# A change to a kernel

A Trainium2 kernel in Tile for eight cores. Each change is traced through the code before it is run; then its result is given, and at the end why.

## The inputs

From the reference program:

~~~python
D_MODEL = 1024
BATCH = 1
SEQ = 2048
DEPTH = 1
D_MIX = 2 * D_MODEL
D_POOL = D_MIX // 2
D_MLSTM = D_MIX - D_POOL
POOL_WINDOWS = (2, 4, 8, 16)
N_POOL_GROUPS = len(POOL_WINDOWS)
POOL_GROUP_DIM = D_POOL // N_POOL_GROUPS
N_HEADS = 4
HEAD_DIM = D_MLSTM // N_HEADS
QKV_BLOCK = 4
N_QKV_BLOCKS = D_MLSTM // QKV_BLOCK
CONV_WIDTH = 5
CHUNK = 128
N_DIRS = 2
EPS = 1e-6
NEG_INF = -1e30
kernel_name = "hymba_pool_mlstm_bidir_block"
_drawn_inputs = setup_float32
def setup_float32(seed: int = 0) -> dict:
    key = jax.random.key(0)
    ks = jax.random.split(key, 20)
    nrm = jax.random.normal
    f32 = jnp.float32
    x = nrm(ks[0], (BATCH, SEQ, D_MODEL), f32)
    norm_in_g = 1.0 + 0.1 * nrm(ks[1], (DEPTH, D_MODEL), f32)
    w_in = nrm(ks[2], (DEPTH, D_MODEL, 2 * D_MIX), f32) * D_MODEL ** -0.5
    pool_w = nrm(ks[3], (DEPTH, N_POOL_GROUPS, POOL_GROUP_DIM, POOL_GROUP_DIM), f32) * POOL_GROUP_DIM ** -0.5
    pool_scale = 1.0 + 0.1 * nrm(ks[4], (DEPTH, D_POOL), f32)
    conv_w = nrm(ks[5], (DEPTH, CONV_WIDTH, D_MLSTM), f32) * CONV_WIDTH ** -0.5
    conv_b = 0.01 * nrm(ks[6], (DEPTH, D_MLSTM), f32)
    w_q = nrm(ks[7], (DEPTH, N_QKV_BLOCKS, QKV_BLOCK, QKV_BLOCK), f32) * QKV_BLOCK ** -0.5
    w_k = nrm(ks[8], (DEPTH, N_QKV_BLOCKS, QKV_BLOCK, QKV_BLOCK), f32) * QKV_BLOCK ** -0.5
    w_v = nrm(ks[9], (DEPTH, N_QKV_BLOCKS, QKV_BLOCK, QKV_BLOCK), f32) * QKV_BLOCK ** -0.5
    w_gates = nrm(ks[10], (DEPTH, N_DIRS, 3 * D_MLSTM, 2 * N_HEADS), f32) * (3 * D_MLSTM) ** -0.5
    b_i = 0.1 * nrm(ks[11], (DEPTH, N_DIRS, N_HEADS), f32)
    b_f = jnp.linspace(3.0, 6.0, N_HEADS, dtype=f32) + 0.1 * nrm(ks[12], (DEPTH, N_DIRS, N_HEADS), f32)
    b_gates = jnp.concatenate([b_i, b_f], axis=-1)
    mh_norm_w = 1.0 + 0.1 * nrm(ks[13], (DEPTH, D_MLSTM), f32)
    skip_w = 1.0 + 0.1 * nrm(ks[14], (DEPTH, D_MLSTM), f32)
    w_out = nrm(ks[15], (DEPTH, D_MIX, D_MODEL), f32) * D_MIX ** -0.5
    norm_out_g = 1.0 + 0.1 * nrm(ks[16], (D_MODEL,), f32)
    return {"x": x, "norm_in_g": norm_in_g, "w_in": w_in, "pool_w": pool_w, "pool_scale": pool_scale,
            "conv_w": conv_w, "conv_b": conv_b, "w_q": w_q, "w_k": w_k, "w_v": w_v,
            "w_gates": w_gates, "b_gates": b_gates, "mh_norm_w": mh_norm_w, "skip_w": skip_w,
            "w_out": w_out, "norm_out_g": norm_out_g}
def setup_float32(seed=0):
    import zlib
    import numpy as np
    out = dict(_drawn_inputs(seed))
    spreads = {}
    factors = {'conv_b': 4.176}
    for name, (base, spread) in spreads.items():
        noise = np.random.default_rng([zlib.crc32(name.encode()), seed]).standard_normal(out[name].shape)
        drawn = base * np.exp(spread * noise) if base else spread * noise
        out[name] = __import__('jax').numpy.asarray(drawn.astype(out[name].dtype))
    for name, factor in factors.items():
        out[name] = (out[name] * factor).astype(out[name].dtype)
    return out
def setup_inputs():
    return {k: jnp.asarray(v).astype(jnp.bfloat16) for k, v in setup_float32(0).items()}
~~~

## The kernel

This version passes the check below.

~~~python
import concourse.tile as tile
from concourse import mybir, bass
from concourse.libnrt import (
    PhysicalAddress,
    get_dma_mask_from_physical,
    logical_to_physical_core_id,
)
from concourse.kernels.custom_comms.operand import DstId, remote_transfer
BF = mybir.dt.bfloat16
F32 = mybir.dt.float32
AF = mybir.ActivationFunctionType
OP = mybir.AluOpType
ET = mybir.EngineType
AX = mybir.AxisListType
WINDOWS = (2, 4, 8, 16)
EPS = 1e-6
NW = 9
POOL0, POOLZ, MX0, MZ0 = 0, 1024, 2048, 3072
def input_shard_spec():
    return {}
def ROW(j):
    return 32 * (j // 4) + j % 4
def _phys(arm):
    base = arm.logical - arm.logical % 8
    return [
        logical_to_physical_core_id(base + r, arm.node_id_4, trn_type="TRN2")
        for r in range(8)
    ]
def _masks(src, ph):
    taken, res = 0, [0] * 8
    order = sorted(
        range(8), key=lambda r: bin(get_dma_mask_from_physical(src, ph[r])).count("1")
    )
    for r in order:
        free = get_dma_mask_from_physical(src, ph[r]) & ~taken
        m = sum(1 << e for e in [e for e in range(16) if free >> e & 1][:2])
        assert bin(m).count("1") == 2
        taken |= m
        res[r] = m
    return res
def _to(ph, r):
    pa = PhysicalAddress.from_phys(ph[r])
    return [DstId(rid=pa.rid, pnc=pa.pnc)]
def kernel(tc, ins, outs):
    nc = tc.nc
    with (
        tc.sbuf_pool(name="sb", bufs=1) as sb,
        tc.sbuf_pool(name="rot", bufs=2) as rot,
        tc.psum_pool(name="ps", bufs=1) as ps,
    ):
        def T(shape, dt, name, tag=None):
            return sb.tile(shape, dt, name=name, tag=tag or name)
        scg = T([36, 8, 2], F32, "scg")
        Cr = [T([128, 8, 258], BF, f"Cr{k}") for k in range(2)]
        Cin = [T([128, 8, 258], BF, f"Cin{k}") for k in range(2)]
        gth = nc.dram_tensor("gth", (8, 2, 128, 1024), BF, kind="Internal")
        pid = nc.partition_id()
        with tc.collective(
            replica_groups=[list(range(8))],
            shared_outs=[scg[:], Cr[0][:], Cr[1][:], Cin[0][:], Cin[1][:], gth[:]],
            sems=8,
        ) as cc:
            with tc.manual_schedule(
                engines={ET.PE, ET.Activation, ET.DVE, ET.Pool, ET.SP}
            ):
                _body(tc, ins, outs[0], pid, sb, rot, ps, T, scg, Cr, Cin, gth, cc)
def _body(tc, ins, out, pid, sb, rot, ps, T, scg, Cr, Cin, gth, cc):
    nc = tc.nc
    V, S, G, PE = nc.vector, nc.scalar, nc.gpsimd, nc.tensor
    x = ins["x"][0]
    def mm_ps(name):
        return ps.tile([128, 512], F32, name=name, tag="mm", bufs=4)
    def p2_ps(name):
        return ps.tile([128, 2, 512], F32, name=name, tag="p2", bufs=2)
    S.preload_act_table_set("natural_log_exp_and_others")
    xt = T([128, 2, 1024], BF, "xt")
    xh = T([16, 1024], BF, "xh")
    prm = T([56, 128], BF, "prm")
    prm2 = T([24, 128], BF, "prm2")
    w4r = T([24, 512], BF, "w4r")
    wgr = T([48, 1024], BF, "wgr")
    brow = T([1, 4, 32], BF, "brow")
    idf = T([128, 128], F32, "idf")
    V.memset(idf[:], 1.0)
    V.memset(brow[:], 0.0)
    G.affine_select(out=idf[:], in_=idf[:], pattern=[[-1, 128]], compare_op=OP.is_equal,
                    fill=0.0, base=0, channel_multiplier=1)
    f16 = T([16, 8], F32, "f16")
    V.memset(f16[:], 1.0)
    V.memset(f16[0:8, 0:1], 0.0)
    G.affine_select(out=f16[:, 7:8], in_=f16[:, 7:8], pattern=[[0, 1]], compare_op=OP.is_ge,
                    fill=0.0, base=7, channel_multiplier=-1)
    nc.sync.dma_start(xt[:, 0, :], x[bass.ds(pid * 256, 128), :])
    nc.sync.dma_start(xt[:, 1, :], x[bass.ds(pid * 256 + 128, 128), :])
    nc.scalar.dma_start(xh[0:8, :], x[bass.ds((pid * 256 + 2040) % 2048, 8), :])
    nc.scalar.dma_start(xh[8:16, :], x[bass.ds((pid * 256 + 256) % 2048, 8), :])
    nc.sync.dma_start(prm[0:8, :], ins["norm_in_g"][0].rearrange("(a p) -> a p", p=128))
    nc.sync.dma_start(prm[8:48, :], ins["conv_w"][0].rearrange("j (a p) -> (j a) p", p=128))
    G.dma_start(prm[48:56, :], ins["conv_b"][0].rearrange("(a p) -> a p", p=128))
    for i, nm in enumerate(("w_q", "w_k", "w_v")):
        G.dma_start(w4r[8 * i : 8 * i + 8, :], ins[nm][0].rearrange("(a n) i o -> a (n i o)", n=32))
    w_in = ins["w_in"][0].rearrange("(k p) e -> p k e", p=128)
    wi = {}
    def load_wi(base, q):
        t = sb.tile([128, 8, 256], BF, name=f"wi{base}_{q}", tag="w", bufs=NW)
        nc.sync.dma_start(t[:], w_in[:, :, base + q * 256 : base + (q + 1) * 256])
        wi[base, q] = t
    for q in range(4):
        load_wi(MX0, q)
    G.dma_start(wgr[:], ins["w_gates"][0].rearrange("d (a p) g -> (d a) (p g)", p=128))
    G.dma_start(
        brow[:, :, 0:4].rearrange("p (k d) h -> p k d h", k=2),
        ins["b_gates"][:].rearrange("l d (k h) -> l k d h", k=2),
    )
    for i, nm in enumerate(("pool_scale", "mh_norm_w", "skip_w")):
        G.dma_start(prm2[8 * i : 8 * i + 8, :], ins[nm][0].rearrange("(a p) -> a p", p=128))
    for q in range(4):
        load_wi(POOL0, q)
    pw = T([128, 4, 2, 256], BF, "pw")
    nc.sync.dma_start(pw[:], ins["pool_w"][0].rearrange("g (c p) d -> p g c d", p=128))
    for base in (POOLZ, MZ0):
        for q in range(4):
            load_wi(base, q)
    wo = []
    for q in range(8):
        t = sb.tile([128, 2, 1024], BF, name=f"wo{q}", tag="w", bufs=NW)
        nc.sync.dma_start(
            t[:], ins["w_out"][0, q * 256 : (q + 1) * 256].rearrange("(k p) d -> p k d", p=128)
        )
        wo.append(t)
    go1 = T([128, 1024], BF, "go1")
    nc.sync.dma_start(go1[:], ins["norm_out_g"][:].partition_broadcast(128))
    idb = T([128, 128], BF, "idb")
    V.tensor_copy(idb[:], idf[:])
    epst = T([128, 1], F32, "epst")
    V.memset(epst[:], EPS)
    bm = T([128, 128], BF, "bm")
    V.memset(bm[:], 1.0)
    bmv = bm[:].rearrange("p (n o) -> p n o", o=4)
    G.affine_select(out=bmv, in_=bmv, pattern=[[-4, 32], [0, 4]], compare_op=OP.is_ge,
                    fill=0.0, base=0, channel_multiplier=1)
    G.affine_select(out=bmv, in_=bmv, pattern=[[4, 32], [0, 4]], compare_op=OP.is_ge,
                    fill=0.0, base=3, channel_multiplier=-1)
    ss = T([128, 3], F32, "ss")
    rs = T([128, 3], F32, "rs")
    ub = T([128, 2, 1024], BF, "ub", "t_ub")
    uh = T([16, 1024], BF, "uh")
    uT = T([128, 8, 272], BF, "uT")
    S.activation(ub[:, 0, :], xt[:, 0, :], AF.Square, accum_out=ss[:, 0:1])
    V.tensor_tensor_reduce(out=ub[:, 1, :], in0=xt[:, 1, :], in1=xt[:, 1, :], op0=OP.mult, op1=OP.add,
                           scale=1.0, scalar=0.0, accum_out=ss[:, 1:2])
    S.activation(rs[:, 0:1], ss[:, 0:1], AF.Ln, scale=1.0 / 1024, bias=epst[:])
    S.activation(rs[:, 0:1], rs[:, 0:1], AF.Exp, scale=-0.5)
    S.activation(rs[:, 1:2], ss[:, 1:2], AF.Ln, scale=1.0 / 1024, bias=epst[:])
    S.activation(rs[:, 1:2], rs[:, 1:2], AF.Exp, scale=-0.5)
    S.activation(uh[:], xh[:], AF.Square, accum_out=ss[0:16, 2:3])
    S.activation(rs[0:16, 2:3], ss[0:16, 2:3], AF.Ln, scale=1.0 / 1024, bias=epst[0:16, :])
    S.activation(rs[0:16, 2:3], rs[0:16, 2:3], AF.Exp, scale=-0.5)
    t = mm_ps("pct")
    tb = t[:].bitcast(BF)
    PE.transpose(tb[:, 0:56], prm[:], idb[0:56, 0:56])
    pc = T([128, 80], F32, "pc")
    V.tensor_copy(pc[:, 0:56], tb[:, 0:56])
    g_in, cb, psc, mhw, skw = pc[:, 0:8], pc[:, 48:56], pc[:, 56:64], pc[:, 64:72], pc[:, 72:80]
    dg = T([128, 8, 5, 128], BF, "dg", "t_dg")
    cwv = pc[:, 8:48].rearrange("p (j a) -> p a j", a=8)
    for a in range(8):
        G.affine_select(out=dg[:, a], in_=cwv[:, a].unsqueeze(2).broadcast_to([128, 5, 128]),
                        pattern=[[0, 5], [-1, 128]], compare_op=OP.is_equal, fill=0.0, base=0,
                        channel_multiplier=1)
    tr = [mm_ps("ut")[:].bitcast(BF).rearrange("p (a c) -> p a c", a=8) for r in range(2)]
    for r in range(2):
        V.tensor_scalar(ub[:, r, :], xt[:, r, :], rs[:, r : r + 1], None, OP.mult)
        for k in range(8):
            PE.transpose(tr[r][:, k, :], ub[:, r, k * 128 : k * 128 + 128], idb[:])
    V.tensor_tensor(uT[:, :, 8:136], tr[0], g_in.unsqueeze(2).broadcast_to([128, 8, 128]), OP.mult)
    for k in range(8):
        S.activation(uT[:, k, 136:264], tr[1][:, k, :], AF.Copy, scale=g_in[:, k : k + 1])
    S.preload_act_table_set("silu_and_others")
    fl16 = T([16, 1], F32, "fl16")
    V.tensor_copy(fl16[:], f16[:, bass.ds(pid, 1)])
    V.tensor_scalar(uh[:], xh[:], rs[0:16, 2:3], fl16[:], OP.mult, OP.mult)
    t = mm_ps("uht")
    trh = t[:].bitcast(BF)[:, 0:128].rearrange("p (a c) -> p a c", a=8)
    for k in range(8):
        PE.transpose(trh[:, k, :], uh[:, k * 128 : k * 128 + 128], idb[0:16, 0:16])
    gb8 = g_in.unsqueeze(2).broadcast_to([128, 8, 8])
    V.tensor_tensor(uT[:, :, 0:8], trh[:, :, 0:8], gb8, OP.mult)
    V.tensor_tensor(uT[:, :, 264:272], trh[:, :, 8:16], gb8, OP.mult)
    t = mm_ps("w4t")
    tb = t[:].bitcast(BF)
    w4v = w4r[:].rearrange("r (p o) -> r o p", o=4)
    for o in range(4):
        PE.transpose(tb[:, o * 24 : o * 24 + 24], w4v[:, o, :], idb[0:24, 0:24])
    w4 = T([128, 24, 4], BF, "w4")
    V.tensor_copy(w4[:].rearrange("p r o -> p o r"), tb[:, 0:96].rearrange("p (o r) -> p o r", o=4))
    BD = T([128, 3, 8, 128], BF, "BD", "t_bd")
    for i in range(3):
        V.tensor_tensor(
            BD[:, i].rearrange("p r (n o) -> p r n o", o=4),
            w4[:, 8 * i : 8 * i + 8].unsqueeze(2).broadcast_to([128, 8, 32, 4]),
            bmv.unsqueeze(1).broadcast_to([128, 8, 32, 4]),
            OP.mult,
        )
    onesb = T([1, 256], BF, "onesb")
    V.memset(onesb[:], 1.0)
    va = T([128, 2, 4, 258], BF, "va")
    V.memset(va[:, :, :, 256:257], 1.0)
    V.memset(va[:, :, :, 257:258], 0.0)
    Cl = [T([128, 8, 258], BF, f"Cl{k}") for k in range(2)]
    for k in range(2):
        V.memset(Cl[k][:, :, 257:258], 0.0)
    ones = T([36, 256], F32, "ones")
    V.memset(ones[:], 1.0)
    we = T([128, 16, 2, 2, 32], BF, "we", "t_we")
    V.memset(we[:], 0.0)
    mp = T([36, 9], F32, "mp")
    V.memset(mp[:, 0:1], 0.0)
    def proj(base, a, lo, hi):
        t = mm_ps("proj")
        w = wi[base, a // 2]
        for k in range(8):
            PE.matmul(t[:, 0 : hi - lo], lhsT=w[:, k, (a % 2) * 128 : (a % 2) * 128 + 128],
                      rhs=uT[:, k, lo:hi], start=(k == 0), stop=(k == 7))
        return t
    mx = T([128, 8, 260], BF, "mx", "t_mx")
    cT = T([128, 8, 256], BF, "cT")
    qT = T([128, 8, 256], BF, "qT")
    cr = T([128, 2, 1024], BF, "cr", "t_cr")
    BT = T([128, 3, 8, 128], BF, "BT", "t_bt")
    Mw = T([128, 8, 128], BF, "Mw")
    wg = T([128, 24, 2, 8], BF, "wg")
    wef = we[:].rearrange("p s k d h -> p s (k d h)")
    gps = p2_ps("gates")[:, 0, :]
    def mx_tile(a):
        t = proj(MX0, a, 6, 266)
        S.copy(mx[:, a, :], t[:, 0:260])
    def bt_tile(i):
        t = mm_ps("btt")
        tb = t[:].bitcast(BF).rearrange("p (a c) -> p a c", a=8)
        for a in range(8):
            PE.transpose(tb[:, a, :], BD[:, i, a, :], idb[:])
        S.copy(BT[:, i], tb)
    def conv_tile(a):
        t = mm_ps("conv")
        for j in range(5):
            PE.matmul(t[:, 0:256], lhsT=dg[:, a, j, :], rhs=mx[:, a, j : j + 256], start=(j == 0), stop=(j == 4))
        S.activation(cT[:, a, :], t[:, 0:256], AF.Silu, bias=cb[:, a : a + 1])
    def v_tile(a):
        t = mm_ps("vrow")
        for r in range(2):
            PE.matmul(t[:, r * 128 : r * 128 + 128], lhsT=mx[:, a, 2 + r * 128 : 130 + r * 128], rhs=BD[:, 2, a],
                      start=True, stop=True)
        V.tensor_copy(va[:, :, a // 2, (a % 2) * 128 : (a % 2) * 128 + 128],
                      t[:, 0:256].rearrange("p (r c) -> p r c", r=2))
    def c_tile(a):
        t = mm_ps("cq")
        tq = t[:, 256:512]
        PE.matmul(tq, lhsT=Mw[:, a], rhs=cT[:, a, :], start=True, stop=True)
        tb = t[:, 0:128].bitcast(BF).rearrange("p (r c) -> p r c", r=2)
        for r in range(2):
            PE.transpose(tb[:, r, :], cT[:, a, r * 128 : r * 128 + 128], idb[:])
        V.tensor_copy(qT[:, a, :], tq)
        V.tensor_copy(cr[:, :, a * 128 : a * 128 + 128], tb)
        if a == 0:
            PE.matmul(gps[:, 0:256], lhsT=brow[:].rearrange("p q h -> p (q h)"), rhs=onesb[:], start=True,
                      stop=False)
        PE.matmul(gps[:, 0:256], lhsT=wef[:, 8 + a], rhs=mx[:, a, 2:258], start=False, stop=False)
        PE.matmul(gps[:, 0:256], lhsT=wef[:, a], rhs=cT[:, a, :], start=False, stop=(a == 7))
    T1 = T([100, 256], F32, "T1")
    R = T([100, 512], BF, "R")
    G.memset(T1[:], 0.0)
    G.memset(R[:], 0.0)
    sel8 = T([128, 8], F32, "sel8")
    one4 = T([128, 4], F32, "one4")
    ftab = T([128, 2, 8], F32, "ftab")
    flg = T([128, 2], F32, "flg")
    corr = T([128, 4, 2, 8], F32, "corr")
    G.memset(sel8[:], 0.0)
    G.memset(one4[:], 1.0)
    for q in range(4):
        c = 4 * (q % 2)
        G.affine_select(out=sel8[32 * q : 32 * q + 32, c : c + 4], in_=one4[32 * q : 32 * q + 32, :],
                        pattern=[[-1, 4]], compare_op=OP.is_equal, fill=0.0, base=0,
                        channel_multiplier=1)
    G.memset(ftab[:], 1.0)
    G.memset(ftab[:, 0, 0:1], 0.0)
    G.memset(ftab[:, 1, 7:8], 0.0)
    G.tensor_copy(flg[:].unsqueeze(2), ftab[:, :, bass.ds(pid, 1)])
    selown = T([36, 128], F32, "selown")
    cnt = T([128, 2, 24], F32, "cnt")
    G.memset(cnt[:], 1.0)
    G.tensor_scalar(cnt[:, 0, 0:8], cnt[:, 0, 0:8], flg[:, 0:1], None, OP.mult)
    G.tensor_scalar(cnt[:, 1, 16:24], cnt[:, 1, 16:24], flg[:, 1:2], None, OP.mult)
    src, n = cnt, 24
    for g, w in enumerate(WINDOWS):
        h = w // 2
        n -= h
        d = T([128, 2, n], F32, f"cw{g}")
        G.tensor_tensor(d[:], src[:, :, 0:n], src[:, :, h : h + n], OP.add)
        st = 8 - (w - 1) // 2
        G.tensor_copy(corr[:, g, 0, :], d[:, 0, st : st + 8])
        G.tensor_copy(corr[:, g, 1, :], d[:, 1, st : st + 8])
        src = d
    selj = T([100, 8, 128], BF, "selj")
    G.tensor_copy(selj[:], sel8[0:100, :].unsqueeze(2).broadcast_to([100, 8, 128]))
    mx_tile(0)
    bt_tile(0)
    bt_tile(1)
    mx_tile(1)
    conv_tile(0)
    bt_tile(2)
    v_tile(0)
    t = mm_ps("wgt")
    tb = t[:].bitcast(BF)
    wgv = wgr[:].rearrange("r (p g) -> r g p", g=8)
    for g in range(8):
        PE.transpose(tb[:, g * 48 : g * 48 + 48], wgv[:, g, :], idb[0:48, 0:48])
    V.tensor_copy(wg[:].rearrange("p a d g -> p g d a"),
                  tb[:, 0:384].rearrange("p (g d a) -> p g d a", g=8, d=2))
    mx_tile(2)
    conv_tile(1)
    for hf in range(2):
        t = mm_ps("mw")
        for a in range(4):
            PE.matmul(t[:, a * 128 : a * 128 + 128], lhsT=BT[:, 0, 4 * hf + a], rhs=BT[:, 1, 4 * hf + a],
                      start=True, stop=True)
        S.mul(Mw[:, 4 * hf : 4 * hf + 4], t[:].rearrange("p (a c) -> p a c", a=4), 1.0 / 16.0)
    v_tile(1)
    t = mm_ps("wet")
    wgf = wg[:].rearrange("p a d g -> p a (d g)")
    for a in range(8):
        PE.matmul(t[:, a * 16 : a * 16 + 16], lhsT=BT[:, 0, a], rhs=wgf[:, a], start=True, stop=False)
        PE.matmul(t[:, a * 16 : a * 16 + 16], lhsT=BT[:, 1, a], rhs=wgf[:, 8 + a], start=False, stop=True)
    for a in range(8):
        PE.matmul(t[:, 128 + a * 16 : 144 + a * 16], lhsT=BT[:, 2, a], rhs=wgf[:, 16 + a], start=True, stop=True)
    tv = t[:, 0:256].rearrange("p (s d k h) -> p s k d h", s=16, d=2, k=2)
    for d in range(2):
        V.tensor_copy(we[:, :, :, d, 0:4], tv[:, :, :, d, :])
    for a in range(3, 8):
        mx_tile(a)
        conv_tile(a - 1)
        v_tile(a - 1)
        c_tile(a - 3)
    conv_tile(7)
    c_tile(5)
    v_tile(7)
    c_tile(6)
    c_tile(7)
    t = mm_ps("pc2")
    tb = t[:].bitcast(BF)
    PE.transpose(tb[:, 0:24], prm2[:], idb[0:24, 0:24])
    V.tensor_copy(pc[:, 56:80], tb[:, 0:24])
    V.reciprocal(corr[:], corr[:])
    for g, w in enumerate(WINDOWS):
        V.tensor_scalar(corr[:, g], corr[:, g], float(w), None, OP.mult)
    yT = T([128, 16, 256], BF, "yT")
    zp = T([128, 8, 256], BF, "zp", "t_we")
    zm = T([128, 8, 256], BF, "zm", "t_mx")
    pxs = {}
    wins = {}
    def pool_x(g):
        px = rot.tile([128, 2, 272], BF, name="px", tag="px", bufs=4)
        for c in range(2):
            t = proj(POOL0, 2 * g + c, 0, 272)
            S.copy(px[:, c, :], t[:, 0:272])
        pxs[g] = px
    def pool_win(g):
        px = pxs[g]
        src, n = px[:], 272
        for w in WINDOWS[: g + 1]:
            h = w // 2
            n -= h
            d = rot.tile([128, 2, 272], F32, name="win", tag="win", bufs=5)
            G.tensor_tensor(d[:, :, 0:n], src[:, :, 0:n], src[:, :, h : h + n], OP.add)
            src = d[:]
        w = WINDOWS[g]
        st = 8 - (w - 1) // 2
        for e in range(2):
            sl = src[:, :, st + 248 * e : st + 248 * e + 8]
            G.tensor_tensor(sl, sl, corr[:, g, e, :].unsqueeze(1).broadcast_to([128, 2, 8]), OP.mult)
        wins[g] = (src, st)
    def pool_pl(g):
        src, st = wins[g]
        px = pxs[g]
        w = WINDOWS[g]
        pl = rot.tile([128, 2, 256], BF, name="pl", tag="pl", bufs=4)
        V.scalar_tensor_tensor(pl[:], src[:, :, st : st + 256], 1.0 / w, px[:, :, 8:264], OP.mult, OP.subtract)
        return pl
    def pool_z(a):
        t = proj(POOLZ, a, 8, 264)
        S.activation(zp[:, a, :], t[:, 0:256], AF.Silu)
    def pool_mix(g, pl):
        for dt in range(2):
            a = 2 * g + dt
            t = mm_ps("mix")
            for c in range(2):
                PE.matmul(t[:, 0:256], lhsT=pw[:, g, c, dt * 128 : dt * 128 + 128], rhs=pl[:, c, :],
                          start=(c == 0), stop=(c == 1))
            V.scalar_tensor_tensor(yT[:, a, :], t[:, 0:256], psc[:, a : a + 1], zp[:, a, :], OP.mult, OP.mult)
    ab = T([36, 256], F32, "ab")
    lf = T([36, 256], F32, "lf")
    ig = T([36, 256], F32, "ig")
    Fr = T([36, 256], F32, "Fr")
    S.preload_act_table_set("natural_log_exp_and_others")
    S.activation(ab[:], gps[64:100, 0:256], AF.Abs)
    S.activation(ab[:], ab[:], AF.Exp, scale=-1.0)
    S.activation(ab[:], ab[:], AF.Ln, bias=1.0)
    V.tensor_copy(ig[:], gps[0:36, 0:256])
    V.scalar_tensor_tensor(lf[:], gps[64:100, 0:256], 0.0, ab[:], OP.min, OP.subtract)
    def scan2(o, d0, d1, init, op0, op1):
        for lo, hi, rev in ((0, 32, False), (32, 36, True)):
            f = (lambda t: t[lo:hi, ::-1]) if rev else (lambda t: t[lo:hi, :])
            ini = init if isinstance(init, float) else init[lo:hi, :]
            V.tensor_tensor_scan(f(o), f(d0), f(d1), ini, op0, op1)
    scan2(Fr, ones, lf, 0.0, OP.mult, OP.add)
    V.tensor_tensor(T1[0:36, :], ig[:], Fr[:], OP.subtract)
    sc = T([36, 2], F32, "sc")
    ng = T([36, 1], F32, "ng")
    V.tensor_reduce(sc[:, 1:2], T1[0:36, :], AX.X, OP.max)
    V.tensor_scalar(ng[:], sc[:, 1:2], -1.0, None, OP.mult)
    S.activation(T1[64:100, :], T1[0:36, :], AF.Exp, bias=ng[:])
    V.tensor_copy(sc[0:32, 0:1], Fr[0:32, 255:256])
    V.tensor_copy(sc[32:36, 0:1], Fr[32:36, 0:1])
    pool_x(0)
    pool_x(1)
    for arm in tc.SwitchCoreId([ET.Pool], n=256):
        ph = _phys(arm)
        me = arm.logical % 8
        ms = _masks(ph[me], ph)
        cc.remote_dma_fused([
            remote_transfer(dst_ids=_to(ph, r), dma_engine_mask=ms[r], remote_sem=cc.sems[0].sem,
                            src=sc[:], dst=scg[:, me, :])
            for r in range(8)
        ])
    cc.wait_inc(cc.sems[0], 16, acquire=[scg[:]])
    gw = T([128, 2, 100], F32, "gw")
    t = mm_ps("gwt")
    for r in range(2):
        PE.transpose(t[:, r * 100 : r * 100 + 100], T1[:, r * 128 : r * 128 + 128], idf[0:100, 0:100])
    V.tensor_copy(gw[:], t[:, 0:200].rearrange("p (r c) -> p r c", r=2))
    pool_win(0)
    pool_win(1)
    wvs, cls = {}, {}
    def cl_w(j):
        wv = rot.tile([128, 2, 258], BF, name="wv", tag="wv", bufs=9)
        for r in range(2):
            V.tensor_scalar(wv[:, r, :], va[:, r, j % 4, :], gw[:, r, 64 + ROW(j) : 65 + ROW(j)], None, OP.mult)
        wvs[j] = wv
    def cl_mm(j, dt):
        h = j % 4
        if j % 2 == 0:
            cls[0] = p2_ps("cl")
        t = cls[0]
        for r in range(2):
            PE.matmul(t[:, j % 2, 0:257], lhsT=cr[:, r, (2 * h + dt) * 128 : (2 * h + dt) * 128 + 128],
                      rhs=wvs[j][:, r, 0:257], start=(r == 0), stop=(r == 1))
    def cl_out(j, dt):
        (V.tensor_copy if dt and j in (3, 7) else S.copy)(Cl[dt][:, j - 1 : j + 1, 0:257], cls[0][:, :, 0:257])
    def cl_send(dt):
        for arm in tc.SwitchCoreId([ET.Pool], n=256):
            ph = _phys(arm)
            me = arm.logical % 8
            ms = _masks(ph[me], ph)
            cc.remote_dma_fused([
                remote_transfer(dst_ids=_to(ph, o), dma_engine_mask=ms[o], remote_sem=cc.sems[1 + dt].sem,
                                src=Cl[dt][:, o], dst=Cr[dt][:, me if o < 4 else 7 - me, :])
                for o in range(8)
            ])
        cc.wait_inc(cc.sems[1 + dt], 16, acquire=[Cr[dt][:]])
    for j in range(8):
        cl_w(j)
    for dt in range(2):
        for j in range(8):
            cl_mm(j, dt)
            if j % 2:
                cl_out(j, dt)
        cl_send(dt)
    V.tensor_copy(selown[:], sel8[0:36, bass.ds(pid, 1)].broadcast_to([36, 128]))
    scp = T([36, 2, 8], F32, "scp")
    V.tensor_copy(scp[0:32], scg[0:32].rearrange("p s k -> p k s"))
    V.tensor_copy(scp[32:36], scg[32:36, ::-1, :].rearrange("p s k -> p k s"))
    V.tensor_tensor_scan(mp[:, 1:9], scp[:, 1, :], scp[:, 0, :], 0.0, OP.max, OP.add)
    df = T([36, 8], F32, "df")
    dd = T([36, 16], F32, "dd")
    V.tensor_tensor(df[:], scp[:, 0, :], mp[:, 1:9], OP.subtract)
    V.tensor_tensor(dd[:, 0:8], mp[:, 0:8], df[:], OP.add)
    V.tensor_tensor(dd[:, 8:16], scp[:, 1, :], df[:], OP.add)
    wd = T([36, 16], F32, "wd")
    S.activation(wd[:], dd[:], AF.Exp)
    mi = T([36, 1], F32, "mi")
    V.tensor_copy(mi[0:32, :], mp[0:32, bass.ds(pid, 1)])
    V.tensor_copy(mi[32:36, :], mp[32:36, bass.ds(7 - pid, 1)])
    mr = T([36, 256], F32, "mr")
    scan2(mr, lf, ig, mi, OP.add, OP.max)
    Mr = T([36, 256], F32, "Mr")
    V.tensor_tensor(Mr[:], mr[:], Fr[:], OP.subtract)
    S.activation(R[0:36, 256:512], Mr[:], AF.Exp, scale=-1.0, bias=mi[:])
    V.tensor_copy(R[0:36, 0:256], Mr[:])
    V.tensor_tensor(R[64:100, 0:256], Mr[:], R[0:36, 0:256], OP.subtract)
    t = mm_ps("wbem")
    PE.matmul(t[:, 0:16], lhsT=selown[:], rhs=wd[:], start=True, stop=True)
    for r in range(2):
        PE.transpose(t[:, 16 + r * 36 : 52 + r * 36], mr[:, r * 128 : r * 128 + 128], idf[0:36, 0:36])
    wb = T([128, 16], F32, "wb")
    V.tensor_copy(wb[:], t[:, 0:16])
    em = T([128, 2, 36], F32, "em")
    S.activation(em[:], t[:, 16:88].rearrange("p (r c) -> p r c", r=2), AF.Exp, scale=-1.0)
    Pm = T([128, 8, 384], BF, "Pm", "t_bt")
    qs = T([128, 8, 2, 256], BF, "qs", "t_bd")
    def scores(h):
        sp = mm_ps("score")
        for r in range(2):
            for dt in range(2):
                PE.matmul(sp[:, r * 256 : r * 256 + 256], lhsT=cT[:, 2 * h + dt, r * 128 : r * 128 + 128],
                          rhs=qT[:, 2 * h + dt, :], start=(dt == 0), stop=(dt == 1))
        mb = p2_ps("mb")
        for d in range(2):
            PE.matmul(mb[:, d, :], lhsT=selj[:, 4 * d + h, :], rhs=R[:], start=True, stop=True)
        iw = rot.tile([128, 2, 256], BF, name="iw", tag="iw", bufs=2)
        S.copy(iw[:], mb[:, :, 256:512])
        for d in range(2):
            j = 4 * d + h
            D = rot.tile([128, 384], BF, name="D", tag="D", bufs=3)
            if d == 0:
                pieces = ((0, 0, 256, 0), (1, 256, 128, 128))
            else:
                pieces = ((0, 0, 128, 0), (1, 128, 256, 0))
            for r, o, n, t0 in pieces:
                S.activation(D[:, o : o + n], mb[:, d, t0 : t0 + n], AF.Exp, scale=-1.0,
                             bias=gw[:, r, ROW(j) : ROW(j) + 1])
            db = D[:].rearrange("p (b t) -> p b t", t=128)[:, 0:3:2, :]
            sg = 1 if d == 0 else -1
            G.affine_select(out=db, in_=db, pattern=[[0, 2], [sg, 128]], compare_op=OP.is_ge, fill=0.0,
                            base=0, channel_multiplier=-sg)
            V.tensor_tensor(qs[:, j], qT[:, 2 * h : 2 * h + 2, :],
                            iw[:, d].unsqueeze(1).broadcast_to([128, 2, 256]), OP.mult)
            for r, o, n, t0 in pieces:
                V.tensor_tensor(Pm[:, j, o : o + n], sp[:, r * 256 + t0 : r * 256 + t0 + n], D[:, o : o + n], OP.mult)
    Cst = T([128, 2, 8, 258], BF, "Cs", "t_dg")
    Cs = [Cst[:, k] for k in range(2)]
    for k in range(2):
        G.memset(Cs[k][:, 0, :], 0.0)
    def owner(dt):
        prev = None
        cas = {}
        for i in range(1, 7):
            cas[i] = rot.tile([128, 258], F32, name="ca", tag="wv", bufs=9)
            S.activation(cas[i][:], Cr[dt][:, i, :], AF.Copy, scale=wb[:, 8 + i : 9 + i])
        for i in range(7):
            P = rot.tile([128, 258], F32, name="P", tag="wv", bufs=9)
            if prev is None:
                V.tensor_scalar(P[:], Cr[dt][:, 0, :], wb[:, 8:9], None, OP.mult)
            else:
                V.scalar_tensor_tensor(P[:], prev[:], wb[:, i : i + 1], cas[i][:], OP.mult, OP.add)
            G.tensor_copy(Cs[dt][:, i + 1, :], P[:])
            prev = P
        for arm in tc.SwitchCoreId([ET.Pool], n=256):
            ph = _phys(arm)
            me = arm.logical % 8
            ms = _masks(ph[me], ph)
            cc.remote_dma_fused([
                remote_transfer(dst_ids=_to(ph, r), dma_engine_mask=ms[r], remote_sem=cc.sems[3 + dt].sem,
                                src=Cs[dt][:, r if me < 4 else 7 - r, :], dst=Cin[dt][:, me])
                for r in range(8)
            ])
        cc.wait_inc(cc.sems[3 + dt], 16, acquire=[Cin[dt][:]])
    pool_x(2)
    scores(0)
    scores(1)
    pool_x(3)
    owner(0)
    scores(2)
    owner(1)
    scores(3)
    S.preload_act_table_set("silu_and_others")
    pool_win(2)
    pool_win(3)
    for g in range(4):
        pool_z(2 * g)
        pool_z(2 * g + 1)
        pls = pool_pl(g)
        pool_mix(g, pls)
    zw = T([128, 8, 256], BF, "zw")
    ckz = T([128, 8, 256], BF, "ckz", "t_ub")
    for a in range(8):
        t = proj(MZ0, a, 8, 264)
        S.activation(zm[:, a, :], t[:, 0:256], AF.Silu)
        V.tensor_scalar(zw[:, a, :], zm[:, a, :], mhw[:, a : a + 1], None, OP.mult)
        V.scalar_tensor_tensor(ckz[:, a, :], cT[:, a, :], skw[:, a : a + 1], zm[:, a, :], OP.mult, OP.mult)
    S.preload_act_table_set("natural_log_exp_and_others")
    og = T([128, 2, 1024], BF, "og", "t_cr")
    ops = {}
    def oproj(tt, e):
        tl = slice(tt * 128, tt * 128 + 128)
        if tt not in ops:
            ops[tt] = [mm_ps("op"), mm_ps("op")]
            for nn in range(2):
                cs = slice(nn * 512, nn * 512 + 512)
                PE.matmul(ops[tt][nn][:], lhsT=idb[:], rhs=xt[:, tt, cs], start=True, stop=False)
        for nn in range(2):
            cs = slice(nn * 512, nn * 512 + 512)
            PE.matmul(ops[tt][nn][:], lhsT=yT[:, e, tl], rhs=wo[e // 2][:, e % 2, cs], start=False, stop=(e == 15))
    def oproj_nn(tt, nn):
        tl = slice(tt * 128, tt * 128 + 128)
        cs = slice(nn * 512, nn * 512 + 512)
        for e in range(8, 16):
            PE.matmul(ops[tt][nn][:], lhsT=yT[:, e, tl], rhs=wo[e // 2][:, e % 2, cs], start=False, stop=(e == 15))
    def head_mm(tt, h):
        a = p2_ps("acc")
        for d in range(2):
            j = 4 * d + h
            if d == 0:
                blk = [(0, tt * 128)] + ([(1, 256)] if tt == 1 else [])
            else:
                blk = ([(0, 0)] if tt == 0 else []) + [(1, 128 + tt * 128)]
            for i, (r, o) in enumerate(blk):
                PE.matmul(a[:, d, 0:257], lhsT=Pm[:, j, o : o + 128], rhs=va[:, r, h, 0:257],
                          start=(i == 0), stop=False)
            for dt in range(2):
                PE.matmul(a[:, d, 0:257], lhsT=qs[:, j, dt, tt * 128 : tt * 128 + 128], rhs=Cin[dt][:, j, 0:257],
                          start=False, stop=(dt == 1))
        return a
    def head_den(u):
        tt, h = units[u]
        a = accs[u]
        rd = rot.tile([128, 2], F32, name="rd", tag="rd", bufs=4)
        V.tensor_tensor(rd[:], a[:, :, 256], em[:, tt, h : h + 33 : 32], OP.max)
        V.scalar_tensor_tensor(rd[:], a[:, :, 256], -1.0, rd[:], OP.mult, OP.max)
        V.reciprocal(rd[:], rd[:])
        hh = rot.tile([128, 256], F32, name="hh", tag="hh", bufs=3)
        S.activation(hh[:], a[:, 0, 0:256], AF.Copy, scale=rd[:, 0:1])
        hhs[u] = hh, rd
    def head_sum(u):
        hh, rd = hhs[u]
        V.scalar_tensor_tensor(hh[:], accs[u][:, 1, 0:256], rd[:, 1:2], hh[:], OP.mult, OP.add)
        st = rot.tile([128, 6], F32, name="st", tag="st", bufs=2)
        mv = rot.tile([128, 2], F32, name="mv", tag="mv", bufs=3)
        V.bn_stats(st[:], hh[:])
        V.bn_aggr(mv[:], st[:])
        rsd = rot.tile([128, 1], F32, name="rsd", tag="rsd", bufs=3)
        S.activation(rsd[:], mv[:, 1:2], AF.Ln, bias=epst[:])
        S.activation(rsd[:], rsd[:], AF.Exp, scale=-0.5)
        hns[u] = mv, rsd
    def head_hn(u):
        mv, rsd = hns[u]
        nm = rot.tile([128, 1], F32, name="nm", tag="nm", bufs=3)
        V.scalar_tensor_tensor(nm[:], mv[:, 0:1], -1.0, rsd[:], OP.mult, OP.mult)
        hn = rot.tile([128, 256], BF, name="hn", tag="hn", bufs=3)
        S.activation(hn[:], hhs[u][0][:], AF.Identity, scale=rsd[:], bias=nm[:])
        t = mm_ps("hnt")
        tb = t[:, 0:128].bitcast(BF).rearrange("p (c t) -> p c t", c=2)
        for c in range(2):
            PE.transpose(tb[:, c, :], hn[:, c * 128 : c * 128 + 128], idb[:])
        hts[u] = tb
    def head_out(u):
        tt, h = units[u]
        tl = slice(tt * 128, tt * 128 + 128)
        ym = rot.tile([128, 2, 128], BF, name="ym", tag="ym", bufs=2)
        V.tensor_tensor(ym[:], hts[u], zw[:, 2 * h : 2 * h + 2, tl], OP.mult)
        V.tensor_tensor(yT[:, 8 + 2 * h : 10 + 2 * h, tl], ym[:], ckz[:, 2 * h : 2 * h + 2, tl], OP.add)
    def final(tt):
        op = ops[tt]
        s2 = rot.tile([128, 2], F32, name="s2", tag="s2", bufs=2)
        jk = rot.tile([128, 512], BF, name="jk", tag="jk", bufs=2)
        for nn in range(2):
            S.activation(jk[:], op[nn][:], AF.Square, accum_out=s2[:, nn : nn + 1])
        rf = rot.tile([128, 1], F32, name="rf", tag="rf", bufs=2)
        V.tensor_tensor(rf[:], s2[:, 0:1], s2[:, 1:2], OP.add)
        S.activation(rf[:], rf[:], AF.Ln, scale=1.0 / 1024, bias=epst[:])
        S.activation(rf[:], rf[:], AF.Exp, scale=-0.5)
        for nn in range(2):
            cs = slice(nn * 512, nn * 512 + 512)
            V.scalar_tensor_tensor(og[:, tt, cs], op[nn][:], rf[:], go1[:, cs], OP.mult, OP.mult)
        for sem, lo, hi in ((5, 0, 128),) if tt == 0 else ((6, 0, 64), (7, 64, 128)):
            for arm in tc.SwitchCoreId([ET.Pool], n=256):
                ph = _phys(arm)
                me = arm.logical % 8
                if me:
                    cc.remote_dma_fused([
                        remote_transfer(dst_ids=_to(ph, 0),
                                        dma_engine_mask=get_dma_mask_from_physical(ph[me], ph[0]),
                                        remote_sem=cc.sems[sem].sem, src=og[lo:hi, tt, :],
                                        dst=gth[me, tt, lo:hi])
                    ])
                else:
                    n_in = sum(bin(get_dma_mask_from_physical(ph[r], ph[0])).count("1") for r in range(1, 8))
                    cc.wait_inc(cc.sems[sem], n_in, acquire=[gth[:, tt, lo:hi]])
    units = [(tt, h) for tt in range(2) for h in range(4)]
    accs, hhs, hns, hts = {}, {}, {}, {}
    for u in range(11):
        if u < 8:
            accs[u] = head_mm(*units[u])
            oproj(0, 2 * u)
            oproj(0, 2 * u + 1)
        if 0 <= u - 1 < 8:
            head_sum(u - 1)
        if 0 <= u - 2 < 8:
            head_hn(u - 2)
        if u < 8:
            head_den(u)
        if 0 <= u - 3 < 8:
            head_out(u - 3)
        if u == 7:
            final(0)
            for e in range(8):
                oproj(1, e)
    oproj_nn(1, 0)
    oproj_nn(1, 1)
    final(1)
    ow = out[0].rearrange("(r h p) c -> r h p c", h=2, p=128)
    for arm in tc.SwitchCoreId([ET.SP], n=256):
        if arm.logical % 8 == 0:
            for tt in range(2):
                nc.sync.dma_start(ow[0, tt], og[:, tt, :])
                for lo, hi in ((0, 128),) if tt == 0 else ((0, 64), (64, 128)):
                    nc.sync.dma_start(ow[1:8, tt, lo:hi], gth[1:8, tt, lo:hi])
~~~

## The check

Each version is built for the chip and then run in the instruction-level simulator with its race detector on. The run must end, and the outputs must be finite and agree with the reference within bounds. A version can fail by a data race, a semaphore race, a deadlock, NaN or inf, wrong values, a read of memory that it has not written, or a refusal by the build. The simulator fills memory that was never written with NaN and refuses most reads of bytes that still belong to an earlier tile. Tile gives a tile its slot at its first write; tiles of one tag take their slots in the order in which the code first writes them, while other ready work may be reordered; a deadlock over slots is found when the kernel is built.

## Change 1, to the kernel above

~~~diff
--- before.py
+++ after.py
@@ -359,12 +359,12 @@
     zm = T([128, 8, 256], BF, "zm", "t_mx")
     pxs = {}
     wins = {}
-    def pool_x(g):
-        px = rot.tile([128, 2, 272], BF, name="px", tag="px", bufs=4)
-        for c in range(2):
-            t = proj(POOL0, 2 * g + c, 0, 272)
-            S.copy(px[:, c, :], t[:, 0:272])
-        pxs[g] = px
+    def pool_x(a):
+        g, c = a // 2, a % 2
+        if c == 0:
+            pxs[g] = rot.tile([128, 2, 272], BF, name="px", tag="px", bufs=4)
+        t = proj(POOL0, a, 0, 272)
+        S.copy(pxs[g][:, c, :], t[:, 0:272])
     def pool_win(g):
         px = pxs[g]
         src, n = px[:], 272
@@ -422,8 +422,8 @@
     S.activation(T1[64:100, :], T1[0:36, :], AF.Exp, bias=ng[:])
     V.tensor_copy(sc[0:32, 0:1], Fr[0:32, 255:256])
     V.tensor_copy(sc[32:36, 0:1], Fr[32:36, 0:1])
-    pool_x(0)
-    pool_x(1)
+    for a in range(3):
+        pool_x(a)
     for arm in tc.SwitchCoreId([ET.Pool], n=256):
         ph = _phys(arm)
         me = arm.logical % 8
@@ -439,6 +439,7 @@
     for r in range(2):
         PE.transpose(t[:, r * 100 : r * 100 + 100], T1[:, r * 128 : r * 128 + 128], idf[0:100, 0:100])
     V.tensor_copy(gw[:], t[:, 0:200].rearrange("p (r c) -> p r c", r=2))
+    pool_x(3)
     pool_win(0)
     pool_win(1)
     wvs, cls = {}, {}
@@ -456,7 +457,7 @@
             PE.matmul(t[:, j % 2, 0:257], lhsT=cr[:, r, (2 * h + dt) * 128 : (2 * h + dt) * 128 + 128],
                       rhs=wvs[j][:, r, 0:257], start=(r == 0), stop=(r == 1))
     def cl_out(j, dt):
-        (V.tensor_copy if dt and j in (3, 7) else S.copy)(Cl[dt][:, j - 1 : j + 1, 0:257], cls[0][:, :, 0:257])
+        (V.tensor_copy if j == 5 else S.copy)(Cl[dt][:, j - 1 : j + 1, 0:257], cls[0][:, :, 0:257])
     def cl_send(dt):
         for arm in tc.SwitchCoreId([ET.Pool], n=256):
             ph = _phys(arm)
@@ -476,6 +477,9 @@
             if j % 2:
                 cl_out(j, dt)
         cl_send(dt)
+    for a in range(4, 8):
+        pool_x(a)
+    pool_win(2)
     V.tensor_copy(selown[:], sel8[0:36, bass.ds(pid, 1)].broadcast_to([36, 128]))
     scp = T([36, 2, 8], F32, "scp")
     V.tensor_copy(scp[0:32], scg[0:32].rearrange("p s k -> p k s"))
@@ -565,22 +569,15 @@
                 for r in range(8)
             ])
         cc.wait_inc(cc.sems[3 + dt], 16, acquire=[Cin[dt][:]])
-    pool_x(2)
-    scores(0)
-    scores(1)
-    pool_x(3)
-    owner(0)
-    scores(2)
-    owner(1)
-    scores(3)
     S.preload_act_table_set("silu_and_others")
-    pool_win(2)
-    pool_win(3)
     for g in range(4):
         pool_z(2 * g)
         pool_z(2 * g + 1)
-        pls = pool_pl(g)
-        pool_mix(g, pls)
+        if g < 3:
+            pool_mix(g, pool_pl(g))
+        if g < 2:
+            owner(g)
+    pool_win(3)
     zw = T([128, 8, 256], BF, "zw")
     ckz = T([128, 8, 256], BF, "ckz", "t_ub")
     for a in range(8):
@@ -588,6 +585,7 @@
         S.activation(zm[:, a, :], t[:, 0:256], AF.Silu)
         V.tensor_scalar(zw[:, a, :], zm[:, a, :], mhw[:, a : a + 1], None, OP.mult)
         V.scalar_tensor_tensor(ckz[:, a, :], cT[:, a, :], skw[:, a : a + 1], zm[:, a, :], OP.mult, OP.mult)
+    pool_mix(3, pool_pl(3))
     S.preload_act_table_set("natural_log_exp_and_others")
     og = T([128, 2, 1024], BF, "og", "t_cr")
     ops = {}
@@ -621,44 +619,54 @@
                 PE.matmul(a[:, d, 0:257], lhsT=qs[:, j, dt, tt * 128 : tt * 128 + 128], rhs=Cin[dt][:, j, 0:257],
                           start=False, stop=(dt == 1))
         return a
-    def head_den(u):
-        tt, h = units[u]
-        a = accs[u]
-        rd = rot.tile([128, 2], F32, name="rd", tag="rd", bufs=4)
-        V.tensor_tensor(rd[:], a[:, :, 256], em[:, tt, h : h + 33 : 32], OP.max)
-        V.scalar_tensor_tensor(rd[:], a[:, :, 256], -1.0, rd[:], OP.mult, OP.max)
-        V.reciprocal(rd[:], rd[:])
-        hh = rot.tile([128, 256], F32, name="hh", tag="hh", bufs=3)
-        S.activation(hh[:], a[:, 0, 0:256], AF.Copy, scale=rd[:, 0:1])
-        hhs[u] = hh, rd
-    def head_sum(u):
-        hh, rd = hhs[u]
-        V.scalar_tensor_tensor(hh[:], accs[u][:, 1, 0:256], rd[:, 1:2], hh[:], OP.mult, OP.add)
-        st = rot.tile([128, 6], F32, name="st", tag="st", bufs=2)
-        mv = rot.tile([128, 2], F32, name="mv", tag="mv", bufs=3)
-        V.bn_stats(st[:], hh[:])
-        V.bn_aggr(mv[:], st[:])
-        rsd = rot.tile([128, 1], F32, name="rsd", tag="rsd", bufs=3)
-        S.activation(rsd[:], mv[:, 1:2], AF.Ln, bias=epst[:])
-        S.activation(rsd[:], rsd[:], AF.Exp, scale=-0.5)
-        hns[u] = mv, rsd
-    def head_hn(u):
-        mv, rsd = hns[u]
-        nm = rot.tile([128, 1], F32, name="nm", tag="nm", bufs=3)
-        V.scalar_tensor_tensor(nm[:], mv[:, 0:1], -1.0, rsd[:], OP.mult, OP.mult)
-        hn = rot.tile([128, 256], BF, name="hn", tag="hn", bufs=3)
-        S.activation(hn[:], hhs[u][0][:], AF.Identity, scale=rsd[:], bias=nm[:])
-        t = mm_ps("hnt")
-        tb = t[:, 0:128].bitcast(BF).rearrange("p (c t) -> p c t", c=2)
-        for c in range(2):
-            PE.transpose(tb[:, c, :], hn[:, c * 128 : c * 128 + 128], idb[:])
-        hts[u] = tb
-    def head_out(u):
-        tt, h = units[u]
-        tl = slice(tt * 128, tt * 128 + 128)
-        ym = rot.tile([128, 2, 128], BF, name="ym", tag="ym", bufs=2)
-        V.tensor_tensor(ym[:], hts[u], zw[:, 2 * h : 2 * h + 2, tl], OP.mult)
-        V.tensor_tensor(yT[:, 8 + 2 * h : 10 + 2 * h, tl], ym[:], ckz[:, 2 * h : 2 * h + 2, tl], OP.add)
+    def step(u):
+        u0 = u if 0 <= u < 8 else None
+        u1 = u - 1 if 0 <= u - 1 < 8 else None
+        u2 = u - 2 if 0 <= u - 2 < 8 else None
+        u3 = u - 3 if 0 <= u - 3 < 8 else None
+        if u2 is not None:
+            mv, rsd = hns[u2]
+            nm = rot.tile([128, 1], F32, name="nm", tag="nm", bufs=3)
+            V.scalar_tensor_tensor(nm[:], mv[:, 0:1], -1.0, rsd[:], OP.mult, OP.mult)
+            hn = rot.tile([128, 256], BF, name="hn", tag="hn", bufs=3)
+            S.activation(hn[:], hhs[u2][0][:], AF.Identity, scale=rsd[:], bias=nm[:])
+            t = mm_ps("hnt")
+            tb = t[:, 0:128].bitcast(BF).rearrange("p (c t) -> p c t", c=2)
+            for c in range(2):
+                PE.transpose(tb[:, c, :], hn[:, c * 128 : c * 128 + 128], idb[:])
+            hts[u2] = tb
+        if u1 is not None:
+            hh, rd = hhs[u1]
+            V.scalar_tensor_tensor(hh[:], accs[u1][:, 1, 0:256], rd[:, 1:2], hh[:], OP.mult, OP.add)
+        if u0 is not None:
+            tt, h = units[u]
+            a = accs[u]
+            rd0 = rot.tile([128, 2], F32, name="rd", tag="rd", bufs=4)
+            V.tensor_tensor(rd0[:], a[:, :, 256], em[:, tt, h : h + 33 : 32], OP.max)
+        if u1 is not None:
+            st = rot.tile([128, 6], F32, name="st", tag="st", bufs=2)
+            V.bn_stats(st[:], hh[:])
+        if u0 is not None:
+            V.scalar_tensor_tensor(rd0[:], a[:, :, 256], -1.0, rd0[:], OP.mult, OP.max)
+        if u3 is not None:
+            tt3, h3 = units[u3]
+            tl = slice(tt3 * 128, tt3 * 128 + 128)
+            ym = rot.tile([128, 2, 128], BF, name="ym", tag="ym", bufs=2)
+            V.tensor_tensor(ym[:], hts[u3], zw[:, 2 * h3 : 2 * h3 + 2, tl], OP.mult)
+        if u0 is not None:
+            V.reciprocal(rd0[:], rd0[:])
+            hh0 = rot.tile([128, 256], F32, name="hh", tag="hh", bufs=3)
+            S.activation(hh0[:], a[:, 0, 0:256], AF.Copy, scale=rd0[:, 0:1])
+            hhs[u] = hh0, rd0
+        if u1 is not None:
+            mv = rot.tile([128, 2], F32, name="mv", tag="mv", bufs=3)
+            V.bn_aggr(mv[:], st[:])
+            rsd = rot.tile([128, 1], F32, name="rsd", tag="rsd", bufs=3)
+            S.activation(rsd[:], mv[:, 1:2], AF.Ln, bias=epst[:])
+            S.activation(rsd[:], rsd[:], AF.Exp, scale=-0.5)
+            hns[u1] = mv, rsd
+        if u3 is not None:
+            V.tensor_tensor(yT[:, 8 + 2 * h3 : 10 + 2 * h3, tl], ym[:], ckz[:, 2 * h3 : 2 * h3 + 2, tl], OP.add)
     def final(tt):
         op = ops[tt]
         s2 = rot.tile([128, 2], F32, name="s2", tag="s2", bufs=2)
@@ -688,25 +696,28 @@
                     cc.wait_inc(cc.sems[sem], n_in, acquire=[gth[:, tt, lo:hi]])
     units = [(tt, h) for tt in range(2) for h in range(4)]
     accs, hhs, hns, hts = {}, {}, {}, {}
+    fill = {
+        0: [(0, 0), (0, 1)], 1: [(0, 2), (0, 3)], 2: [(0, 4), (0, 5)], 3: [(0, 6), (0, 7)],
+        4: [(0, 8), (0, 9), (0, 10), (0, 11)], 5: [(0, 12), (0, 13)], 6: [(0, 14), (0, 15)],
+        7: [(1, e) for e in range(5)], 8: [(1, 5), (1, 6), (1, 7), (1, 8), (1, 9)],
+        9: [(1, 10), (1, 11)], 10: [(1, 12), (1, 13)],
+    }
+    scores(0)
+    scores(1)
     for u in range(11):
         if u < 8:
             accs[u] = head_mm(*units[u])
-            oproj(0, 2 * u)
-            oproj(0, 2 * u + 1)
-        if 0 <= u - 1 < 8:
-            head_sum(u - 1)
-        if 0 <= u - 2 < 8:
-            head_hn(u - 2)
-        if u < 8:
-            head_den(u)
-        if 0 <= u - 3 < 8:
-            head_out(u - 3)
-        if u == 7:
+        if u == 0:
+            scores(2)
+        step(u)
+        if u == 1:
+            scores(3)
+        for tt, e in fill[u]:
+            oproj(tt, e)
+        if u == 6:
             final(0)
-            for e in range(8):
-                oproj(1, e)
-    oproj_nn(1, 0)
-    oproj_nn(1, 1)
+    oproj(1, 14)
+    oproj(1, 15)
     final(1)
     ow = out[0].rearrange("(r h p) c -> r h p c", h=2, p=128)
     for arm in tc.SwitchCoreId([ET.SP], n=256):
~~~

### Trace

**Step 1. Hunks in order.**
- `pool_x(a)`: now one 128-row half per call; `px` tile made at `c == 0`; tags `px` (4), `mm` (4).
- Gate section: `pool_x(0..2)` before the `scg` send, `pool_x(3)` after `gw`.
- `cl_out`: VectorE takes `j == 5` for both `dt`, instead of j 3 and 7 for dt 1.
- After `cl_send`: `pool_x(4..7)` and `pool_win(2)`; tags `px`, `win` (5).
- Pool/z section: `scores` removed from here, `owner(g)` inside the loop for g 0 and 1, `pool_win(3)` after it, `pool_mix(3, ...)` after the MZ loop; tags `wv` (9), `win`, `pl`, sems 3 and 4.
- `step(u)` replaces `head_den`, `head_sum`, `head_hn`, `head_out`; tags `rd`, `hh`, `st`, `mv`, `rsd`, `nm`, `hn`, `ym`, `mm`.
- Main loop: `fill` table, `scores` placed around units 0 and 1, `final(0)` at u 6; tags `p2` (2), `mm`.

**Step 2. Is each half of `px` written before it is read?**
`pool_x(0)` makes `pxs[0]` and writes `[:, 0, :]`; `pool_x(1)` writes `[:, 1, :]`; calls 2 and 3 do the same for `pxs[1]`. `pool_win(0)` and `pool_win(1)` follow `pool_x(3)`. Calls 4 to 7 fill `pxs[2]` and `pxs[3]` before `pool_win(2)`. There are four tiles in four buffers, so no reuse occurs. `proj` reads `wi[POOL0, a // 2]` in the old order.

**Step 3. The `w` tag, nine slots.**
Load order is MX 4, POOL 4, POOLZ 4, MZ 4, `wo` 8. PE use order is still MX, POOL (a 0..7), POOLZ, MZ, then `oproj`. POOLZ q 1..3 and MZ q 0 take the MX slots; MZ q 1..3 and `wo0` take POOL slots. Each later load therefore waits on earlier PE work, with no PE instruction waiting on a load that itself waits for that instruction.

**Step 4. `cl_out`.**
At j=5 the tile `cls[0]` holds j 4 and 5, and VectorE copies `[:, :, 0:257]` to `Cl[dt][:, 4:6, 0:257]`. The other pairs (0:2, 2:4, 6:8) go to ScalarE. Column 257 was memset. All eight groups are covered for both dt, in disjoint regions. PSUM to SBUF in bf16 is legal on VectorE, and the two engines hold different `p2` tiles, so different banks.

**Step 5. `win`, five slots.**
Tiles come as d0; d1a, d1b; d2a, d2b, d2c; then four for g=3. When `pool_win(2)` runs, d0 and d1b are held until `pool_pl(0)` and `pool_pl(1)`; three more make five at most. Could GpSimd stall for ever there? Even if d2c had to take d0's slot, it would wait for `pool_pl(0)` on VectorE. VectorE work before that reads `scg` (its wait is ahead of `pool_win` on GpSimd), `sel8`, `gw` and PSUM; none comes from GpSimd after `pool_win(2)`. `pool_win(3)` now follows `pool_pl(0..2)`, so at most two of its tiles are live. `pool_mix(3, pool_pl(3))` follows `pool_win(3)`. No cycle.

**Step 6. `owner` ahead of `scores`.**
It reads `Cr[dt]` (acquired in `cl_send`), `wb` (written after `wbem`) and `Cs`, whose slot 0 is memset by GpSimd before the definition. `t_dg` passed from `dg`, last read by `conv_tile(7)`. `wv`: the eight `wv` tiles are done after `cl_mm(7, 1)`; six `ca` plus P0..P2 make nine. P1 frees `ca1` and, with the copy into `Cs`, P0, so P3 onward fit. `owner(1)` finds the tiles of `owner(0)` consumed by earlier VectorE and GpSimd instructions.

The active ACT set there is `silu_and_others`; `owner` uses only `AF.Copy`. The Trainium skill's ScalarE page says that cheap functions such as copy appear in every set. This closes.

**Step 7. Cross-core waits.**
Sem 3 gets 16 (eight senders, two engines each) once, sem 4 likewise; no semaphore serves two exchanges. A core's send in `owner(0)` needs VectorE past `pool_mix(0, ...)`, hence `pool_win(0)` on GpSimd, which is earlier. `owner(1)` needs `pool_pl(1)` and the sem 3 wait, which every core can reach. `pool_win(3)` sits behind the sem 4 wait, but no send of sem 3 or 4 needs it. No cross-core cycle.

**Step 8. `scores` in the new place.**
`Exp` in `scores` comes after `preload_act_table_set("natural_log_exp_and_others")`. `Pm` and `qs` for j=h and 4+h are written by `scores(h)`: h 0 and 1 before the loop, h 2 in u=0, h 3 in u=1. `head_mm(2)` and `head_mm(3)` start at u 2 and 3. Their inputs `cT`, `qT`, `gw`, `R`, `selj` are never overwritten.

**Step 9. `p2`, two slots of two banks.**
First-write order: mb0, mb1, acc0, mb2, acc1, mb3, acc2, acc3. Does acc1 block? acc0 is alive until `V.scalar_tensor_tensor(hh[:], accs[u1][:, 1, 0:256], ...)` in step 1, but mb2 is read out by `S.copy(iw...)` and the `Exp` calls of `scores(2)`, which stand before. Even on acc0's slot, that VectorE line precedes the lines in step 1 that read acc1, so nothing circular. mb3 comes after step 1 released acc0. At u=2, acc1 is live and mb3 is drained. At u=7, acc6 and acc7 share the two.

**Step 10. `mm`, four slots.**
After `scores(2)` and step 0, `oproj(0, 0)` takes two slots until `final(0)`. Two remain for sp3, then `hnt`. In step u, `hnt(u-2)` is written before `ym` reads `hnt(u-3)`: two live, total four. At u=7, `ops[1]` waits for `final(0)`, issued after u=6 with all sixteen e done, and needs nothing of u=7. Free.

**Step 11. `step(u)` by hand.**
u=0: `rd0`, max, reciprocal, `hh0`; stored. u=1: `hh` of unit 0 is summed, `rd0` of unit 1 formed, `st`, `mv`, `rsd` for unit 0. u=2: `nm` and `hn` read `hns[0]`, `hhs[0]`, both set by step 1; `mv` is rebound only later. u=3: `ym` reads `hts[0]`, and `yT[8:10]` is written. u=10: only u3=7 runs, with `tt3, h3` = (1, 3). `hh` has three buffers: at step u the write of `hh0` follows the read of `hh(u-2)`. `mv`, `rsd`, `st` reach two live. Every VectorE instruction has one PSUM tensor input: the accumulators meet `em` or SBUF `hh`. Sound.

**Step 12. Are `yT` slices ready for each `fill` entry?**
tt 0: head h is written at step 3+h, so e 8..9 at step 3, 10..11 at 4, 12..13 at 5, 14..15 at 6. `fill[4]` uses 8..11 after step 4, `fill[5]` 12, 13, `fill[6]` 14, 15. tt 1: head h at step 7+h; `fill[8]` uses 8, 9; `fill[9]` 10, 11; `fill[10]` 12, 13; the trailing calls use 14, 15 after step 10. e 0..7 come from `pool_mix`, 6 and 7 from the moved `pool_mix(3, ...)`, all ahead. Each e occurs once per tt, `start` only on the `xt` matmul, `stop` at e=15.

**Step 13. Tail.**
`final(0)` now issues on GpSimd at u=6; the last GpSimd work before it is the `affine_select` of `scores(3)` at u=1, and core 0 sends nothing in `final(1)`, so core 0's wait on sem 5 holds nothing back. `og` has taken `cr`'s slot, last read in `cl_mm`. Rebinding `tt`, `e` in `_body` touches no closure that uses them free.

**Step 14. Forecast.**
No fault was found. The riskiest new access is acc1 claiming a `p2` slot while acc0 is still live; the drained mb2 closes it, and the step 1 line reading `accs[u1][:, 1, 0:256]` precedes any read of acc1. The version is expected to pass.

Verdict before the run: it passes the check (chance of passing: 86 in 100).

### Result

The version passed the check.

## Why change 1 passed

A near version deadlocked:

~~~text
concourse.bass_interp.DeadlockException: Deadlock detected!
Tile mb_2610 (needed by I-2611, InstMatmult from kernel.py::523) is waiting for a slot of tag 'p2' of pool 'ps' (bufs=2); all of that tag's slots are held by acc_2551, acc_2597.
If the tiles on a line above must be live at the same time, raise bufs= for their tag or give some of them another tag.
Core 0, ins I-2612, InstMatmult from kernel.py::523 deadlocked waiting for instruction I-2611, InstMatmult from kernel.py::523 to start in instruction I-2612
Core 0, ins I-2614, InstTensorCopy from kernel.py::525 deadlocked waiting for instruction I-2611, InstMatmult from kernel.py::523 to complete in instruction I-2614
[cut]
~~~

From that version to this one:

~~~diff
--- before.py
+++ after.py
@@ -708,7 +708,9 @@
         if u < 8:
             accs[u] = head_mm(*units[u])
-        if u < 2:
-            scores(u + 2)
+        if u == 0:
+            scores(2)
         step(u)
+        if u == 1:
+            scores(3)
         for tt, e in fill[u]:
             oproj(tt, e)
~~~

The place that the near version broke is tag `p2`, with `bufs=2`. By the end of `head_mm` at u=1, acc0 and acc1 hold both slots. acc0's last reader is the `V.scalar_tensor_tensor` on `accs[u1][:, 1, 0:256]` in `step(1)`. acc1's is the same line in `step(2)`. `scores(3)` writes a third `p2` tile, mb.

The printed version calls `step(u)` first and `if u == 1: scores(3)` after it, so acc0 is released before mb asks for its slot. At u=0 `scores(2)` may precede `step(0)`: only acc0 is then live, and the mb of `scores(1)` is drained within that function.

The near version ran `scores(u + 2)` before `step(u)` for u=1 as well. Its message says `mb_2610` waits for tag `p2`, held by `acc_2551, acc_2597`; these are acc0 and acc1, since the mb of `scores(3)` is the only one first written after two acc tiles. VectorE, issued in program order under `manual_schedule`, meets `scores(3)`'s product with `iw` before the line that frees acc0. `iw` needs mb, and mb needs that slot, which closes the cycle.

The deciding rule comes from the code and the message: a tile's slot frees only after its last access, and where all of a tag's slots are held and `manual_schedule` fixes each engine's order, the last access of at least one holder must not sit behind the waiting tile's readers.

On a chip. No chip run of this version is shown, and a pass in the simulator leaves that open.

The trace in hindsight. Step 9 decided it: "mb3 comes after step 1 released acc0". The last step named acc1 as the riskiest access, but the near run broke at mb3.

False:
- Step 5, "its wait is ahead of pool_win on GpSimd"; step 7, "sits behind the sem 4 wait" and sem 3 as a need of `owner(1)`; step 13, "core 0's wait on sem 5": by default `cc.wait_inc` executes nothing and holds no engine; this core's later accesses to the `acquire=` buffers wait for the count.
- Step 11, "`mv`, `rsd`, `st` reach two live": one of each, since each is last read before the next is written.
- Step 11, "Every VectorE instruction has one PSUM tensor input": `bn_stats(st[:], hh[:])` has none.

The pass settles the slot orders of steps 5, 6, 9 and 10 for the build and simulator.

To carry over. When a function that opens a rotating PSUM tile is moved into a software-pipelined loop under `manual_schedule`, count the tiles of that tag still live at the call and, if they fill its `bufs`, check that the last reader of one of them is issued before the new tile's readers.
